# A change to a kernel

A Trainium2 kernel in raw Bass. Each change is traced through the code before it is run; then its result is given, and at the end why.

## The inputs

From the reference program:

~~~python
D_MODEL = 1024
BATCH = 1
SEQ = 512
DEPTH = 1
CTX_LEN = 256
GRID_W = 64
N_SUBLAYERS = 3
D_FF = 2816
FFN_HALF = 0.5
GLA_HEADS = 4
GLA_DK = 64
GLA_DV = 128
GLA_GATE_RANK = 16
GLA_GATE_NORMALIZER = 16.0
HGRN_HEADS = 4
HGRN_DK = 128
HGRN_DV = 128
GLA_QK = GLA_HEADS * GLA_DK
GLA_V = GLA_HEADS * GLA_DV
HGRN_K = HGRN_HEADS * HGRN_DK
HGRN_V = HGRN_HEADS * HGRN_DV
MIX_WIDTH = GLA_V + HGRN_V
IN_SPLITS = (GLA_QK, GLA_QK, GLA_V, GLA_V, GLA_GATE_RANK, GLA_GATE_RANK, HGRN_K, HGRN_K, HGRN_K, HGRN_V, HGRN_V)
IN_WIDTH = sum(IN_SPLITS)
CHUNK = 32
LN_EPS = 1e-5
NORM_EPS = 1e-6
POS_THETA = 10000.0
DN_ALPHA = (2.0 * DEPTH) ** 0.25
DN_BETA = (8.0 * DEPTH) ** -0.25
kernel_name = "hybrid_gla_hgrn2_dit_layer"
_drawn_inputs = setup_inputs
def setup_inputs(seed: int = 0) -> dict:
    key = jax.random.key(seed)
    ks = jax.random.split(key, 24)
    f32 = jnp.float32
    def w(k, shape, fan_in, scale=1.0):
        return jax.random.normal(k, shape, f32) * (scale * fan_in ** -0.5)
    def noise(k, shape, scale):
        return jax.random.normal(k, shape, f32) * scale
    n_mod = 3 * N_SUBLAYERS
    return {
        "x": jax.random.normal(ks[0], (BATCH, SEQ, D_MODEL), f32),
        "c": jax.random.normal(ks[1], (BATCH, D_MODEL), f32),
        "ctx": jax.random.normal(ks[2], (BATCH, CTX_LEN, D_MODEL), f32),
        "c_ctx": jax.random.normal(ks[3], (D_MODEL,), f32),
        "w_ada": w(ks[4], (DEPTH, D_MODEL, n_mod * D_MODEL), D_MODEL, 0.5),
        "b_ada": noise(ks[5], (DEPTH, n_mod * D_MODEL), 0.02),
        "ln_gain": 1.0 + noise(ks[6], (DEPTH, N_SUBLAYERS, D_MODEL), 0.05),
        "ln_bias": noise(ks[7], (DEPTH, N_SUBLAYERS, D_MODEL), 0.02),
        "ffn1_w_in": w(ks[8], (DEPTH, D_MODEL, 2 * D_FF), D_MODEL),
        "ffn1_w_out": w(ks[9], (DEPTH, D_FF, D_MODEL), D_FF, DN_BETA),
        "w_mix_in": w(ks[10], (DEPTH, D_MODEL, IN_WIDTH), D_MODEL),
        "gla_a2_fwd": w(ks[11], (DEPTH, GLA_GATE_RANK, GLA_QK), GLA_GATE_RANK),
        "gla_a2_bwd": w(ks[12], (DEPTH, GLA_GATE_RANK, GLA_QK), GLA_GATE_RANK),
        "gla_a_bias_fwd": noise(ks[13], (DEPTH, GLA_QK), 0.1),
        "gla_a_bias_bwd": noise(ks[14], (DEPTH, GLA_QK), 0.1),
        "hgrn_lb_logits": noise(ks[15], (2, DEPTH + 1, HGRN_K), 0.1),
        "gla_norm_gain": 1.0 + noise(ks[16], (DEPTH, GLA_DV), 0.05),
        "hgrn_norm_gain": 1.0 + noise(ks[17], (DEPTH, HGRN_DV), 0.05),
        "w_mix_out": w(ks[18], (DEPTH, MIX_WIDTH, D_MODEL), MIX_WIDTH, DN_BETA),
        "ffn2_w_in": w(ks[19], (DEPTH, D_MODEL, 2 * D_FF), D_MODEL),
        "ffn2_w_out": w(ks[20], (DEPTH, D_FF, D_MODEL), D_FF, DN_BETA),
    }
def setup_inputs(seed=0):
    import zlib
    import numpy as np
    out = dict(_drawn_inputs(seed))
    spreads = {}
    factors = {'ctx': 7.275,
     'c_ctx': 8.0,
     'b_ada': 5.222,
     'gla_a2_fwd': 3.587,
     'gla_a_bias_fwd': 8.0,
     'gla_a_bias_bwd': 8.0,
     'hgrn_lb_logits': 8.0,
     'gla_norm_gain': 8.0,
     'hgrn_norm_gain': 8.0}
    for name, (base, spread) in spreads.items():
        noise = np.random.default_rng([zlib.crc32(name.encode()), seed]).standard_normal(out[name].shape)
        drawn = base * np.exp(spread * noise) if base else spread * noise
        out[name] = jnp.asarray(drawn.astype(out[name].dtype))
    for name, factor in factors.items():
        out[name] = (out[name] * factor).astype(out[name].dtype)
    return out
~~~

## The kernel

This version passes the check below. Parts that the changes do not touch are left out, as marked.

~~~python
from contextlib import ExitStack
import concourse.bass as bass
from concourse import mybir
F32 = mybir.dt.float32
F32R = mybir.dt.float32r
I32 = mybir.dt.int32
ALU = mybir.AluOpType
ACT = mybir.ActivationFunctionType
P = 128
D = 1024
KT = D // P
FF = 2816
# ... lines 13 to 16 left out
CHUNK = 32
CPT = P // CHUNK
# ... lines 19 to 24 left out
R_BADA, R_GBIAS, R_LB, R_GAIN, R_C = 0, 72, 76, 92, 94
N_ROWS = 110
SLOT = 8 * 256
ADA_FIRST, ADA_BLOCKS, ADA_SLOTS = 8, 36, 6
ADA_SEQ = [0, 4, 1, 5, 2, 6, 3, 7] + list(range(8, ADA_BLOCKS))
# ... lines 30 to 47 left out
    jobs.extend(("V", v, ab) for v in range(2) for ab in range(2))
    jobs.append(("LR",))
    for g, (kind, _) in enumerate(GROUPS):
        jobs.extend(("mix", g, name) for name in (("q", "gate0", "k", "gate1") if kind == "G" else
                                                  ("q", "f0", "gate0", "f1")))
    jobs.extend(("early", ks) for ks in range(2))
    jobs.extend((("mo", 1, 0), ("mo", 0, 1), ("mo", 1, 1)))
    ffn("L2")
    return jobs
JOBS = weight_jobs()
JOB = {key: i for i, key in enumerate(JOBS)}
def last_out_job(key):
    tag, part, half, _ = key
    return JOB["mo", half, 1] if tag == "M" else JOB[tag, "out", part, half, len(OUT_STEPS[FFN_PARTS[tag][part]]) - 1]
L2_FIRST = JOB["L2", "in", 0, 0]
def slot_of(i):
# ... lines 64 to 69 stand in the diff
def counted(keys):
    return {key: i for i, key in enumerate(keys)}
def out_keys(tag):
    tiles = TC if tag == "C" else TL
    return [(tag, part, half, i) for part in range(len(FFN_PARTS[tag])) for half in range(2) for i in range(tiles)]
MERGED_ORDER = [(0, 0), (0, 1), (1, 0), (1, 1), (0, 2), (1, 2), (0, 3), (1, 3)]
Y = counted(out_keys("L1") + out_keys("C") + [("M", 0, half, i) for half, i in MERGED_ORDER] + out_keys("L2"))
LAST_TILE = {"L1": TL - 1, "C": TC - 1, "M": TL - 1, "L2": TL - 1}
YS = counted([key for key in Y if key[3] != LAST_TILE[key[0]]])
HID = counted([(tag, part, j) for tag in ("L1", "C", "L2") for part, n in enumerate(FFN_PARTS[tag]) for j in range(n)])
PRE = counted([("ctx", 0, i) for i in range(TC)] + [("lat", 1, i) for i in range(TL)]
              + [("ctx", 1, i) for i in range(TC)] + [("lat", 2, i) for i in range(TL)])
POST = counted([("lat", 0, i) for i in range(TL)] + [("ctx", 0, i) for i in range(TC)]
               + [("lat", s, i) for s in (1, 2) for i in range(TL)])
STAT = counted([("pre", "lat", 0, i) for i in range(TL)] + [("pre", "ctx", 0, i) for i in range(TC)]
               + [("post", "lat", 0, i) for i in range(TL)] + [("pre", "lat", 1, i) for i in range(TL)]
# ... lines 86 to 107 left out
def build(nc, t, out):
    with ExitStack() as ctx:
        def sb(name, shape, dt=F32, where=ctx):
            return where.enter_context(nc.sbuf_tensor(name, shape, dt))
        def sem(name):
            return ctx.enter_context(nc.semaphore(name))
# ... lines 114 to 118 left out
        ones = sb("ones", [P, P])
        cols = sb("cols", [P, N_ROWS])
        mods = sb("mods", [P, 72, 2])
        scale1 = sb("scale1", [P, KT, 2])
# ... lines 123 to 125 left out
        c_cols = sb("c_cols", [P, KT, CHUNK])
        quad_sum = sb("quad_sum", [P, 2])
# ... lines 128 to 136 left out
        a2 = [sb(f"a2_{d}", [32, 256]) for d in range(2)]
        dn = [sb(f"dn{d}", [P, NH]) for d in range(2)]
        fq = [sb(f"fq{d}", [P, NH]) for d in range(2)]
        fu = [sb(f"fu{d}", [P, NH]) for d in range(2)]
        em = [sb(f"em{d}", [P, 1]) for d in range(2)]
        dec = [sb(f"dec{d}", [P, TL]) for d in range(2)]
        sb("w_offset", [P, 120])
        with ExitStack() as s0:
            w_raw = [sb(f"w_raw{s}", [P, SLOT], F32, s0) for s in range(2)]
            w_hi = [sb(f"w_hi{s}", [P, SLOT], F32R, s0) for s in range(2)]
            w_lo = [sb(f"w_lo{s}", [P, SLOT], F32R, s0) for s in range(2)]
            gain_bias_b = sb("gain_bias_b", [P, 2, D], F32, s0)
            gate_b = sb("gate_b", [P, D], F32, s0)
            xn = sb("xn", [P, D], F32, s0)
            hfull0 = sb("hfull", [P, KT, P], F32, s0)
            with ExitStack() as s3:
# ... lines 153 to 159 stand in the diff
                    prow = sb("prow", [8, W], F32, s1)
                    pcol = sb("pcol", [P, W], F32, s1)
                    tri = sb("tri", [P, 2, P], F32, s1)
# ... lines 163 to 168 stand in the diff
                    between_h = [sb(f"h_full{i}", [P, KT, P], F32, s1) for i in range(1, TL)]
                    between_xn = sb("xn_other", [P, D], F32, s1)
                    between_sq = sb("x_squares", [P, D], F32, s1)
                with ExitStack() as s1:
                    hid_last = [sb(f"hid_{x}_last", [P, 11, W], F32R, s1) for x in ("hi", "lo")]
            with ExitStack() as s3:
                w_hi.append(sb("w_hi2", [P, SLOT], F32R, s3))
                sb("glu_place", [P, 2, W], F32, s3)
                w_lo.append(sb("w_lo2", [P, SLOT], F32R, s3))
        gain_b, bias_b = gain_bias_b[:, 0, :], gain_bias_b[:, 1, :]
        for block in (xc, gain_bias_b):
            ada_slots.append(block[:, :, :].rearrange("p a (b c) -> p (a b) c", c=256))
        sums = small[:, 0:3 * TL].rearrange("p (a b) -> p a b", b=3)
        mod_k = hfull0[:, :, :].rearrange("p (a b) c -> p a (b c)", a=2)
        first_row = glu[:, 0, :]
        first_xn = xn[:, :], hfull0[:, :, :].rearrange("p a b -> p (a b)")
# ... lines 185 to 194 left out
            Q = [beside[5][:, i * SEQ:(i + 1) * SEQ] for i in range(2)]
            def per_direction(d):
                return (sb(f"tail{d}", [P, TOK], F32, s2), sb(f"tail_u{d}", [P, 3 * P], F32, s2),
                        sb(f"kinv{d}", [P, SEQ], F32, s2), sb(f"qdec{d}", [P, SEQ], F32, s2),
                        sb(f"qstate{d}", [P, SEQ], F32, s2))
            set0 = per_direction(0)
            attT = [sb(f"attT{d}", [P, TL, P], F32, s2) for d in range(2)]
            ktok = sb("ktok", [P, 5, P], F32, s2)
            St = sb("state", [P, TL, P], F32, s2)
            sb("unused", [P, 256], F32, s2)
            mT = sb("mT", [P, KT, SEQ], F32, s2)
            vtok = sb("vtok", [P, TT, D], F32, s2)
            set1 = per_direction(1)
            gates = [sb(f"gate{i}", [P, SEQ], F32, s2) for i in range(4)]
            lr = sb("lr", [32, TOK], F32, s2)
            SQ = sb("squares", [P, SEQ], F32, s2)
# ... lines 211 to 218 stand in the diff
        def x_of(what, i):
            return xl[:, i, :] if what == "lat" else xc[:, i, :]
        def stat_col(what, i):
            return i if what == "lat" else TL + i
        def is_last(q):
            return q >= PRE["lat", 2, 0]
        def h_full(q):
            i = q - PRE["lat", 2, 0]
            return (between_h[i - 1] if i > 0 else hfull0)[:, :, :]
        def x_norm(q):
            return (between_xn if is_last(q) and (q - PRE["lat", 2, 0]) % 2 else xn)[:, :]
        def hidden_bank(tag, part, j):
            return 6 if (tag, part, j) == ("L2", 0, 2) else 2 * (j % 2)
        def turn_banks(q):
            if is_last(q):
                return (0, 1) if q == PRE["lat", 2, 1] else (4, 5)
            return (5, 6) if q < PRE["ctx", 1, 0] else (6, 7)
        def ada_slot(m):
            return ada_slots[m % ADA_SLOTS if m < ADA_FIRST else 0]
# ... lines 238 to 287 left out
        s_pcol = sem("position_columns_loaded")
        s_ones = sem("ones_loaded")
        s_spread = sem("row_spreader_ready")
        s_posps = sem("position_rows_spread")
        s_fxn = sem("first_tokens_normalized")
        s_fturned = sem("first_tokens_turned")
        s_xnT = sem("first_turned_tokens_taken")
        s_fada = sem("first_ada_products_done")
        s_frow = sem("first_ada_rows_taken")
        s_fpair = sem("first_ada_pair_turned")
        s_fout = sem("first_ada_pair_evacuated")
        s_hk = sem("first_h_tile_ready")
        s_loaded = [sem(f"slot{s}_loaded") for s in range(2)]
        s_hi = [sem(f"slot{s}_hi_ready") for s in range(3)]
        s_lo = [sem(f"slot{s}_lo_ready") for s in range(3)]
        s_done = [sem(f"slot{s}_products_done") for s in range(3)]
# ... lines 304 to 312 stand in the diff
        s_silu_c = sem("silu_c_ready")
        s_lbe = sem("lb_exp_ready")
        s_own = sem("vector_chain")
        s_scale = sem("scale_ready")
        s_stat = sem("stats_ready")
        s_std = sem("std_ready")
        s_xn = sem("xn_ready")
        s_turned = sem("x_turned")
        s_mod = sem("modulated")
        s_hhi = sem("h_hi_ready")
        s_fmod = sem("first_h_tile_modulated")
        s_lbd = sem("lb_differences_ready")
        s_fhi = sem("first_h_tile_hi_ready")
        s_h = sem("h_ready")
        s_gb = sem("gain_bias_loaded")
        s_gate_ps = sem("gate_rows_made")
# ... lines 329 to 412 left out
        def _(sp):
            def load(i):
# ... lines 415 to 420 left out
                if key[1:2] == ("in",):
# ... lines 422 to 425 left out
                    for u in range(2):
                        sp.dma_start(dst[:, :, u, :], src[:, :, u * FF + c0:u * FF + c0 + P]).then_inc(s_loaded[s], 16)
                        if (i, u) == (1, 0):
                            sp.dma_start(ones[:, :], t["k_ones"]).then_inc(s_ones, 16)
# ... lines 430 to 464 left out
            for m in range(ADA_SLOTS):
                sp.wait_ge(s_ada_first[m], 32 if m + ADA_SLOTS < ADA_FIRST else 16)
# ... lines 467 to 488 left out
        def _(pool):
            def ada(m):
                if m > ADA_FIRST:
                    pool.wait_ge(s_ada_done, m - ADA_FIRST)
                elif m >= ADA_SLOTS:
                    pool.wait_ge(s_fada, m + 1 - ADA_SLOTS if m < ADA_FIRST else ADA_FIRST)
                b = ADA_SEQ[m]
                pool.dma_start(ada_slot(m)[:, :, :], wad[:, :, b * 256:(b + 1) * 256]
                               ).then_inc(s_ada_first[m % ADA_SLOTS] if m < ADA_FIRST else s_ada_loaded, 16)
            def positions(i):
                pool.wait_ge(s_x[i], 16)
                pool.wait_ge(s_pcol, 16)
                nc.gpsimd.tensor_tensor(xl[:, i, W:D], xl[:, i, W:D], pcol[:, :], ALU.add).then_inc(s_pos, 1)
            nc.gpsimd.memset(c_cols[:, :, :], 0.0).then_inc(s_czero, 1)
# ... lines 503 to 505 left out
            pool.wait_ge(s_ones, 16)
            for m in range(ADA_SLOTS):
                ada(m)
# ... lines 509 to 514 left out
            for m in range(ADA_SLOTS, ADA_FIRST):
                ada(m)
# ... lines 517 to 520 left out
            nc.gpsimd.memset(smask[:, CHUNK::HALF], 1.0).then_inc(s_zero, 1)
            for m in range(ADA_FIRST, ADA_BLOCKS):
                ada(m)
# ... lines 524 to 531 left out
            def plus_one(g, name):
# ... lines 533 to 535 left out
                nc.gpsimd.tensor_scalar(buf, buf, BIG, 1.0, ALU.min, ALU.add).then_inc(s_sc, 1)
            def state_queries(g, d):
# ... lines 538 to 541 left out
                nc.gpsimd.tensor_tensor(QST[d][:, :].rearrange("p (n c) -> p n c", c=HALF),
                                        QDEC[d][:, :].rearrange("p (n c) -> p n c", c=HALF),
                                        fq[d][:, :].unsqueeze(2).to_broadcast([P, NH, HALF]), ALU.mult
# ... lines 545 to 561 left out
        def _(act):
# ... lines 563 to 575 left out
            def std_of(what, stream, s, a, b):
                act.wait_ge(s_stat, STAT[what, stream, s, b - 1] + 1)
                c = stat_col(stream, 0)
                nc.scalar.activation(std[:, c + a:c + b], mv[:, c + a:c + b, 1], ACT.Sqrt, bias=eps_ln[:, :]
                                     ).then_inc(s_std, 1)
            def centred_std(what, s, i):
                act.wait_ge(s_stat, STAT[what, "lat", s, i] + 1)
                nc.scalar.activation(between_sq[:, :], xl[:, i, :], ACT.Square, bias=mv[:, i, 0:1], scale=-1.0,
                                     accum_out=mv[:, i, 1:2]).then_inc(s_sum, 1)
                act.wait_ge(s_sum, STAT[what, "lat", s, i] - STAT["post", "lat", 1, 0] + 1)
                nc.scalar.activation(std[:, i:i + 1], mv[:, i, 1:2], ACT.Sqrt, bias=eps_ln[:, :], scale=1.0 / D
                                     ).then_inc(s_std, 1)
            def modulate(q):
# ... lines 589 to 596 left out
                for k in range(KT):
                    ins = nc.scalar.activation(h_full(q)[:, k, :], ps[:, turn_banks(q)[k // 4], (k % 4) * P:(k % 4 + 1) * P],
                                               ACT.Identity, bias=mods[:, (3 * s + 1) * KT + k, v:v + 1],
                                               scale=scale1[:, k, v:v + 1])
# ... lines 601 to 660 left out
            nc.scalar.activation(c_cols[:, :, 0:2].rearrange("p k v -> p v k"),
                                 cols[:, R_C:R_C + 16].rearrange("p (v k) -> p v k", v=2), ACT.Silu
                                 ).then_inc(s_silu_c, 1)
# ... lines 664 to 681 left out
            for pair in range(4):
                act.wait_ge(s_scale, pair + 1)
                for k in (2 * pair, 2 * pair + 1):
                    if k >= 2:
                        act.wait_ge(s_hk, k - 1)
                    nc.scalar.activation(mod_k[:, k % 2, :], xnT[:, k, :], ACT.Identity, bias=mods[:, KT + k, 0:1],
                                         scale=scale1[:, k, 0:1]).then_inc(s_fmod, 1)
# ... lines 689 to 737 left out
            def gla_abs(g, d):
                act.wait_ge(s_z, Z[g, d] + 1)
                act.wait_ge(s_ld, n2(g, d) - 1)
                bias = cols[:, R_GBIAS + 2 * d + g:R_GBIAS + 2 * d + g + 1]
                nc.scalar.activation(X0[:, CTX:TOK], ps[:, 0, :], ACT.Abs, bias=bias)
                nc.scalar.activation(X0[:, 0:CTX], ps[:, 1, 0:CTX], ACT.Abs, bias=bias).then_inc(s_abs, 1)
            def gla_log(g, d):
# ... lines 745 to 747 left out
                nc.scalar.activation(X0, X0, ACT.Ln, bias=1.0).then_inc(s_lz, 1)
            def decays(g, d):
# ... lines 750 to 758 left out
                mid = (CHUNK - 1) if d == 0 else (SEQ - CHUNK)
# ... lines 760 to 774 left out
            def inverse_rms(g):
                for hd, _, _ in heads_of(g):
                    act.wait_ge(s_ms, hd + 1)
                    nc.scalar.activation(squares_of(hd), ps[:, ms_bank(g, hd), :], ACT.Ln, bias=eps_rms[:, :],
# ... lines 779 to 913 left out
                std_of("post", "lat", 2, i, i + 1)
        @block.vector
        def _(dve):
            own = [0]
            def link(ins):
                own[0] += 1
                ins.then_inc(s_own, 1)
                dve.wait_ge(s_own, own[0])
            def wait_done(i):
                dve.wait_ge(s_done[slot_of(i)], USES[i] + 1)
            def split_lo(i):
                if i >= len(JOBS):
                    return
                s, n = slot_of(i), USES[i]
                raw, hi, lo = weights(i)
                dve.wait_ge(s_hi[s], n + 1)
# ... lines 930 to 943 stand in the diff
                    ins = nc.vector.bn_stats(stats[:, 6 * h:6 * h + 6], x[:, h * W:(h + 1) * W])
                link(ins)
                nc.vector.bn_aggr(mv[:, c, :], stats[:, :]).then_inc(s_stat, 1)
                dve.wait_ge(s_stat, STAT[what, stream, s, i] + 1)
            def half_statistics(i, h):
                dve.wait_ge(s_yev, Y["L2", 1, h, i] + 1)
                ins = nc.vector.bn_stats(last_stats[:, i, 6 * h:6 * h + 6], xl[:, i, h * W:(h + 1) * W])
                if h:
                    link(ins)
                    nc.vector.bn_aggr(mv[:, i, :], last_stats[:, i, :]).then_inc(s_stat, 1)
                    dve.wait_ge(s_stat, STAT["post", "lat", 2, i] + 1)
            def reciprocal_std(what, stream, s, i):
                c = stat_col(stream, i)
                dve.wait_ge(s_std, STD[what, stream, s, i])
                link(nc.vector.reciprocal(rstd[:, c:c + 1], std[:, c:c + 1]))
            def normalize(stream, s, i):
# ... lines 960 to 965 left out
                nc.vector.tensor_scalar(x_norm(q), x, mv[:, c, 0:1], rstd[:, c:c + 1], ALU.subtract, ALU.mult
# ... lines 967 to 971 left out
            def post_center(stream, s, i):
                c, x = stat_col(stream, i), x_of(stream, i)
                dve.wait_ge(s_gb, 32 * (s + 1))
                link(nc.vector.scalar_tensor_tensor(out=x, in0=x, scalar=mv[:, c, 0:1], in1=gain_b[:, :],
                                                    op0=ALU.subtract, op1=ALU.mult))
            def post_scale(stream, s, i):
                c, x = stat_col(stream, i), x_of(stream, i)
                reciprocal_std("post", stream, s, i)
                nc.vector.scalar_tensor_tensor(out=x, in0=x, scalar=rstd[:, c:c + 1], in1=bias_b[:, :],
                                               op0=ALU.mult, op1=ALU.add).then_inc(s_xnew, 1)
                dve.wait_ge(s_xnew, POST[stream, s, i] + 1)
            def add_output(key, gate):
# ... lines 984 to 991 left out
                link(nc.vector.tensor_tensor(bank, bank, gate_b[:, half * W:(half + 1) * W], ALU.mult))
                if tag == "M":
                    ins = nc.vector.scalar_tensor_tensor(out=x, in0=x, scalar=ALPHA, in1=bank, op0=ALU.mult, op1=ALU.add,
                                                         accum_out=sums[:, i, half:half + 1])
                elif part == 0:
                    ins = nc.vector.scalar_tensor_tensor(out=x, in0=x, scalar=ALPHA, in1=bank, op0=ALU.mult, op1=ALU.add)
                else:
                    ins = nc.vector.tensor_tensor(x, x, bank, ALU.add)
                ins.then_inc(s_yev, 1)
            def post_mean(i):
                dve.wait_ge(s_yev, Y["M", 0, 1, i] + 1)
                nc.vector.tensor_scalar(mv[:, i, 0:1], sums[:, i, 0:1], sums[:, i, 1:2], 1.0 / D, ALU.add, ALU.mult
                                        ).then_inc(s_stat, 1)
            def post_norm(i):
                reciprocal_std("post", "lat", 1, i)
                post_center("lat", 1, i)
                nc.vector.scalar_tensor_tensor(out=xl[:, i, :], in0=xl[:, i, :], scalar=rstd[:, i:i + 1], in1=bias_b[:, :],
                                               op0=ALU.mult, op1=ALU.add, accum_out=sums[:, i, 2:3]).then_inc(s_xnew, 1)
                dve.wait_ge(s_xnew, POST["lat", 1, i] + 1)
                nc.vector.tensor_scalar(mv[:, i, 0:1], sums[:, i, 2:3], 1.0 / D, None, ALU.mult).then_inc(s_stat, 1)
            def scale_of(s):
                dve.wait_ge(s_ada_out, (0, 12, 24)[s])
                dve.wait_ge(s_mod, (0, PRE["ctx", 0, TC - 1] + 1, PRE["ctx", 1, TC - 1] + 1)[s])
                nc.vector.tensor_scalar(scale1[:, :, :], mods[:, 24 * s:24 * s + 8, :], 1.0, None,
                                        ALU.add).then_inc(s_scale, 1)
            def ffn(tag, gate):
                c0, n = tokens_of(tag)
                hid_hi, hid_lo = hidden_of(tag)
                tiles_out = TC if tag == "C" else TL
                b = 0
# ... lines 1022 to 1029 stand in the diff
                        dve.wait_ge(s_silu, idx + 1)
                        hf = glu[:, j % 2, 0:n]
                        nc.vector.tensor_tensor(hf, ps[:, hidden_bank(tag, part, j) + 1, 0:n], hf, ALU.mult).then_inc(s_hf, 1)
                        dve.wait_ge(s_hidhi, idx + 1)
# ... lines 1034 to 1048 stand in the diff
                                    if (tag, part, half) == ("L2", 1, 0):
                                        half_statistics(tile, 0)
                                    if (tag, part, half) == ("L2", 1, 1):
                                        half_statistics(tile, 1)
                                        post_center("lat", 2, tile)
# ... lines 1054 to 1061 stand in the diff
                    if b == 3:
                        dve.wait_ge(s_ctx, 32)
                        for i in range(TC):
                            statistics("pre", "ctx", 0, i)
                    if b == 4:
                        normalize("ctx", 0, 0)
                    if b == 5:
                        low_part(PRE["ctx", 0, 0])
                        normalize("ctx", 0, 1)
                    if b == 6:
                        low_part(PRE["ctx", 0, 1])
                if tag == "C":
                    if 1 <= b <= 4:
                        if b == 1:
                            dve.wait_ge(s_yev, Y["L1", 1, 1, TL - 1] + 1)
                        statistics("post", "lat", 0, b - 1)
# ... lines 1078 to 1089 left out
            nc.vector.tensor_copy(spread.rearrange("p (a b) -> p a b", b=64),
                                  ident[0:8, 0:8].unsqueeze(2).to_broadcast([8, 8, 64])).then_inc(s_spread, 1)
            def first_statistics(i):
                dve.wait_ge(s_x[i], 16)
                dve.wait_ge(s_posps, i + 1)
                link(nc.vector.tensor_tensor(xl[:, i, 0:W], ps[:, i, :], xl[:, i, 0:W], ALU.add))
                dve.wait_ge(s_pos, i + 1)
                statistics("pre", "lat", 0, i)
            def first_normalize(i):
# ... lines 1099 to 1101 left out
                nc.vector.tensor_scalar(first_xn[i % 2], xl[:, i, :], mv[:, i, 0:1], rstd[:, i:i + 1], ALU.subtract, ALU.mult
                                        ).then_inc(s_fxn, 1)
            def first_modulation(pair):
# ... lines 1105 to 1111 left out
                dst = mods[:, 0:16, :].rearrange("p (u b j) v -> p u b j v", u=2, b=4)[:, :, pair, :, :]
                bias = cols[:, 0:16].rearrange("p (u b j) -> p u b j", u=2, b=4)[:, :, pair, :]
                nc.vector.tensor_tensor(dst, first_ada_ps, bias.unsqueeze(3).to_broadcast([P, 2, 2, 2]), ALU.add
                                        ).then_inc(s_fout, 1)
                dve.wait_ge(s_fout, pair + 1)
                nc.vector.tensor_scalar(scale1[:, 2 * pair:2 * pair + 2, :], mods[:, 2 * pair:2 * pair + 2, :], 1.0, None,
                                        ALU.add).then_inc(s_scale, 1)
# ... lines 1119 to 1124 left out
            nc.vector.tensor_copy(cols[:, :], cols_ps).then_inc(s_cols, 1)
# ... lines 1126 to 1131 left out
            link(nc.vector.tensor_tensor(quad_sum[:, :], ident[:, 0:2], ident[:, CHUNK:CHUNK + 2], ALU.add))
            link(nc.vector.tensor_tensor(quad_sum[:, :], quad_sum[:, :], ident[:, 2 * CHUNK:2 * CHUNK + 2], ALU.add))
            nc.vector.tensor_tensor(quad_sum[:, :], quad_sum[:, :], ident[:, 3 * CHUNK:3 * CHUNK + 2],
                                    ALU.add).then_inc(s_quad, 1)
# ... lines 1136 to 1142 left out
            lg = cols[:, R_LB:R_LB + 16].rearrange("p (d l h) -> p d l h", d=2, l=2)
# ... lines 1144 to 1148 left out
            dve.wait_ge(s_ones, 16)
            for d in range(2):
                src, dst = (ident[:, :], tri[:, d, :]) if d == 0 else (ident[:, ::-1], tri[:, d, ::-1])
                ins = nc.vector.tensor_tensor_scan(dst, ones[:, :], src, 0.0, ALU.mult, ALU.add)
# ... lines 1153 to 1155 left out
            link(nc.vector.tensor_tensor(lb1[:, :, :], ex[:, :, 0, :], ex[:, :, 1, :], ALU.add))
            link(nc.vector.reciprocal(lb1[:, :, :], lb1[:, :, :]))
            link(nc.vector.tensor_tensor(lb[:, :, :], ex[:, :, 0, :], lb1[:, :, :], ALU.mult))
            link(nc.vector.tensor_scalar(lb1[:, :, :], lb[:, :, :], -1.0, 1.0, ALU.mult, ALU.add))
# ... lines 1160 to 1175 left out
            def forget_plus_one(g, d):
                dve.wait_ge(s_e, FG[g, d] + 1)
                nc.vector.tensor_scalar(X0, X0, BIG, 1.0, ALU.min, ALU.add).then_inc(s_e1, 1)
            def forget(g, d):
                n = GROUPS[g][1]
                dve.wait_ge(s_sig, FG[g, d] + 1)
                nc.vector.tensor_scalar(X0, X0, lb1[:, d, n:n + 1], lb[:, d, n:n + 1], ALU.mult, ALU.add).then_inc(s_f, 1)
                dve.wait_ge(s_f, FG[g, d] + 1)
                dve.wait_ge(s_tail, n2(g, d) - 1)
                nc.vector.tensor_scalar(K, X0, -1.0, 1.0, ALU.mult, ALU.add).then_inc(s_kf, 1)
            def gla_min(g, d):
                dve.wait_ge(s_abs, Z[g, d] + 1)
                dve.wait_ge(s_tail, n2(g, d) - 1)
                bias = cols[:, R_GBIAS + 2 * d + g:R_GBIAS + 2 * d + g + 1]
                nc.vector.tensor_scalar(EX[:, CTX:TOK], ps[:, 0, :], bias, 0.0, ALU.add, ALU.min)
                nc.vector.tensor_scalar(EX[:, 0:CTX], ps[:, 1, 0:CTX], bias, 0.0, ALU.add, ALU.min).then_inc(s_zm, 1)
# ... lines 1192 to 1196 left out
            def scans(g, d):
# ... lines 1198 to 1204 left out
                nc.vector.tensor_tensor_scan(bx, smask[:, :], lx, 0.0, ALU.mult, ALU.add)
                one = ones[:, 0:1].to_broadcast([P, CTX - 1])
                src, dst = (L[:, 1:CTX][:, ::-1], CS[0][:, 0:CTX - 1][:, ::-1]) if d == 0 else (L[:, 0:CTX - 1], CS[1][:, 1:CTX])
                nc.vector.tensor_tensor_scan(dst, one, src, 0.0, ALU.mult, ALU.add).then_inc(s_scan, 1)
                dve.wait_ge(s_scan, n2(g, d))
                b3, c3 = (x.rearrange("p (n c) -> p n c", c=HALF) for x in (B, C))
                mid, edge = (CHUNK - 1, HALF - 1) if d == 0 else (CHUNK, 0)
                nc.vector.tensor_tensor(c3, b3, b3[:, :, mid:mid + 1].to_broadcast([P, NH, HALF]), ALU.subtract
# ... lines 1213 to 1215 left out
                link(nc.vector.tensor_tensor(dn[d][:, here], c3[:, here, edge], b3[:, there, mid], ALU.add))
                dve.wait_ge(s_tail, n2(g, d) - 1)
                nc.vector.tensor_tensor(EX[:, CTX:TOK].rearrange("p (n c) -> p n c", c=HALF),
                                        dn[d][:, :].unsqueeze(2).to_broadcast([P, NH, HALF]), c3, ALU.subtract
                                        ).then_inc(s_df, 1)
            def decayed(g, d):
                dve.wait_ge(s_q, g + 1)
                dve.wait_ge(s_eq, n2(g, d))
                nc.vector.tensor_tensor(QDEC[d][:, :], Q[g % 2], QDEC[d][:, :], ALU.mult).then_inc(s_qdec, 1)
# ... lines 1225 to 1229 left out
                nc.vector.tensor_tensor(KINV[d][:, :], K[:, CTX:TOK], KINV[d][:, :], ALU.mult).then_inc(s_kinv, 1)
            def tails(g, d):
                dve.wait_ge(s_ex, n2(g, d))
                nc.vector.tensor_tensor(TAIL[d][:, :], K, EX, ALU.mult).then_inc(s_tail, 1)
                dve.wait_ge(s_fac, n2(g, d))
                nc.vector.tensor_tensor(dec[d][:, :], fq[d][:, second_half(d)], fu[d][:, first_half(d)], ALU.mult
# ... lines 1236 to 1238 left out
                nc.vector.tensor_tensor(TAILU[d][:, :].rearrange("p (n c) -> p n c", c=HALF),
                                        TAILX[d][:, a * HALF:(a + 6) * HALF].rearrange("p (n c) -> p n c", c=HALF),
                                        fu[d][:, a:a + 6].unsqueeze(2).to_broadcast([P, 6, HALF]), ALU.mult
                                        ).then_inc(s_tailu, 1)
            def mask(g, d, hd):
# ... lines 1244 to 1251 left out
                nc.vector.copy_predicated(attT[d][:, :, :], amask[:, d, :].unsqueeze(1).to_broadcast([P, TL, P]),
                                          ps[:, att_bank(g, hd), :].rearrange("p (a b) -> p a b", b=P)).then_inc(s_am, 1)
            def states(g, d):
# ... lines 1255 to 1257 left out
                for step in range(TL):
                    u = ps[:, 5, step * P:(step + 1) * P]
                    if step == 0:
                        ins = nc.vector.tensor_scalar(St[:, 0, :], u, em[d][:, 0:1], None, ALU.mult)
                    else:
                        tile = order(d)[step - 1]
                        ins = nc.vector.scalar_tensor_tensor(out=St[:, step, :], in0=St[:, step - 1, :],
                                                             scalar=dec[d][:, tile:tile + 1], in1=u,
                                                             op0=ALU.mult, op1=ALU.add)
# ... lines 1267 to 1269 left out
            def merged(g):
                gcol = R_GAIN if GROUPS[g][0] == "G" else R_GAIN + 1
                for hd, _, _ in heads_of(g):
                    dve.wait_ge(s_rinv, hd + 1)
                    sq = mT[:, KT - 1, :] if hd in (1, 3) else SQ[:, :]
                    nc.vector.scalar_tensor_tensor(out=mT[:, hd, :], in0=ps[:, o_bank(g, hd), :],
                                                   scalar=cols[:, gcol:gcol + 1], in1=sq, op0=ALU.mult, op1=ALU.mult
# ... lines 1277 to 1279 left out
                    nc.vector.tensor_tensor(mT[:, hd, :], mT[:, hd, :], gates[hd % 4][:, :], ALU.mult).then_inc(s_m, 1)
            def hgrn_q(g):
                dve.wait_ge(s_ss, SILU[g, "q"] + 1)
                nc.vector.scalar_tensor_tensor(out=Q[g % 2], in0=Q[g % 2], scalar=128.0 ** -0.5, in1=ps[:, 2, :],
                                               op0=ALU.mult, op1=ALU.mult).then_inc(s_q, 1)
            def head_gate(g, name):
                buf = silu_buffer(g, name)
                dve.wait_ge(s_ss, SILU[g, name] + 1)
                nc.vector.tensor_tensor(buf, buf, ps[:, 2, :], ALU.mult).then_inc(s_gv, 1)
# ... lines 1289 to 1409 left out
            normalize("lat", 2, 3)
            low_part(PRE["lat", 2, 2])
            low_part(PRE["lat", 2, 3])
            ffn("L2", ("lat", 2))
        @block.tensor
        def _(pe):
            def product(dst, s_high, s_low, m_high, m_low, start, stop):
                nc.tensor.matmul(dst, s_low, m_high, start=start, stop=False)
                nc.tensor.matmul(dst, s_high, m_low, start=False, stop=False)
                return nc.tensor.matmul(dst, s_high, m_high, start=False, stop=stop)
            def ready(i):
                pe.wait_ge(s_lo[slot_of(i)], USES[i] + 1)
            def project(i, width, c, m, cells, k0=0, k1=KT):
                hi, lo = (x.rearrange("p (k c) -> p k c", c=width) for x in weights(i)[1:])
                for bank, a, n, off in cells:
                    for k in range(k0, k1):
# ... lines 1426 to 1447 stand in the diff
                if q and q != PRE["lat", 2, 1]:
                    pe.wait_ge(s_mod, q)
                for k in range(KT):
                    ins = nc.tensor.transpose(ps[:, turn_banks(q)[k // 4], (k % 4) * P:(k % 4 + 1) * P],
                                              x_norm(q)[:, k * P:(k + 1) * P], ident[:, :])
                ins.then_inc(s_turned, 1)
            def gate_rows(n, blocks):
                s, v = ((0, 0), (0, 1), (1, 0), (2, 0))[n]
                pe.wait_ge(s_ada_out, blocks - ADA_FIRST)
                b = (5, 5, 4, 6)[n]
                for k in range(KT):
                    column = mods[:, (3 * s + 2) * KT + k, v:v + 1].to_broadcast([P, P])
                    ins = nc.tensor.matmul(ps[:, b + k // 4, (k % 4) * P:(k % 4 + 1) * P], column, ident[:, :],
                                           start=True, stop=True)
                ins.then_inc(s_gate_ps, 1)
            def hidden_free(tag, part, j):
                idx = HID[tag, part, j]
                if (tag, part) == ("L2", 0) and j <= 2:
                    pe.wait_ge(s_hf, idx - j)
                    pe.wait_ge(s_yev, Y[(("M", 0, 0, 1), ("M", 0, 0, 3), ("M", 0, 1, 3))[j]] + 1)
                    return
                if j >= 2:
                    pe.wait_ge(s_hf, idx - 1)
                    return
                pe.wait_ge(s_hf, idx - j)
                pe.wait_ge(s_yev, Y[tag, part, 0, 0] if j else max(Y[tag, part, 0, 0] - TL, 0))
            def hidden(tag, part, j, a, n, last=True):
                i = JOB[tag, "in", part, j]
                c0 = tokens_of(tag)[0]
                ready(i)
# ... lines 1478 to 1485 stand in the diff
                    ins.then_inc(s_done[slot_of(i)], 1)
            def out_half(tag, part, half, b):
                tiles = FFN_PARTS[tag][part]
                hid_hi, hid_lo = hidden_of(tag)
                base = HID[tag, part, 0]
                steps = len(OUT_STEPS[tiles])
                n_tiles = TC if tag == "C" else TL
                for s in range(steps):
                    i = JOB[tag, "out", part, half, s]
                    k0, kk = out_k(tag, part, s)
                    hi, lo = (x.rearrange("p (k c) -> p k c", c=W) for x in weights(i)[1:])
                    ready(i)
                    for tile in range(n_tiles):
                        if s == 0:
                            if half == 0:
                                pe.wait_ge(s_hf, base + (tiles if y_bank((tag, part, 0, tile)) in
                                                         (2 * ((tiles - 1) % 2), 2 * ((tiles - 1) % 2) + 1) else tiles - 1))
                            else:
                                pe.wait_ge(s_hf, base + tiles)
                                if tag != "C":
                                    pe.wait_ge(s_yev, Y[tag, part, 1, 0] - (3 if tile == 3 else 4))
                                    if tag == "L1" and part == 0 and tile == 0:
                                        pe.wait_ge(s_gate, 1)
                                    if tag == "L2" and part == 0 and tile == 2:
                                        pe.wait_ge(s_gate, 4)
                        for k in range(kk):
                            pe.wait_ge(s_hid, base + k0 + k + 1)
                            c = slice(tile * P, (tile + 1) * P)
                            ins = product(ps[:, y_bank((tag, part, half, tile)), :], hid_hi[:, k0 + k, c],
                                          hid_lo[:, k0 + k, c], hi[:, k, :], lo[:, k, :],
                                          k0 + k == 0, k0 + k == tiles - 1)
                        if tile == n_tiles - 1:
# ... lines 1518 to 1525 stand in the diff
                    b += 1
                return b
            def last_half():
                part, half = 1, 1
                tiles = FFN_PARTS["L2"][part]
                base = HID["L2", part, 0]
                hid_hi, hid_lo = hid_last
                pe.wait_ge(s_hid, base + tiles)
                for s, tile in LAST_ORDER:
                    i = JOB["L2", "out", part, half, s]
                    k0, kk = out_k("L2", part, s)
                    hi, lo = (x.rearrange("p (k c) -> p k c", c=W) for x in weights(i)[1:])
                    ready(i)
                    if s == 0:
                        pe.wait_ge(s_yev, Y["L2", part, 1, 0] - (3 if tile == 3 else 4))
# ... lines 1541 to 1578 left out
            def first_ada(m):
# ... lines 1580 to 1582 left out
                for k in range(KT):
                    q0 = (k % CPT) * CHUNK
                    ins = nc.tensor.matmul(first_row_ps[m % 2][q0:q0 + CHUNK, :], c_cols[:, k, :], ada_slot(m)[:, k, :],
                                           start=k < CPT, stop=k >= KT - CPT)
                ins.then_inc(s_fada, 1)
            def first_pair_turn(pair):
# ... lines 1589 to 1592 left out
                for u in range(2):
                    for j in range(2):
                        c = 256 * u + j * P
                        ins = nc.tensor.matmul(first_ada_ps[:, u, j, :], first_row[:, c:c + P], quad_sum[:, :],
# ... lines 1597 to 1628 left out
            pe.wait_ge(s_silu_c, 1)
# ... lines 1630 to 1805 left out
            def mean_squares(g):
                for hd, _, _ in heads_of(g):
# ... lines 1808 to 1811 left out
                    nc.tensor.matmul(ps[:, ms_bank(g, hd), :], ones[:, :], sq, start=True, stop=True).then_inc(s_ms, 1)
# ... lines 1813 to 1934 left out
def constants():
    import numpy as np
    j, i = np.meshgrid(np.arange(P), np.arange(P), indexing="ij")
    same = j // CHUNK == i // CHUNK
    prow, pcol = position_rows()
    starts = np.where(np.arange(TOK) % CHUNK == 0, 0.0, 1.0)
    return {
        "k_ident": np.eye(P, dtype=np.float32),
        "k_ones": np.ones((P, P), np.float32),
        "k_cmask": (j[:, 0:1] // CHUNK == np.arange(CPT)[None, :]).astype(np.float32),
# ... lines 1945 to 1969 left out
~~~

## The check

Each version is built for the chip and then run in the instruction-level simulator with its race detector on. The run must end, and the outputs must be finite and agree with the reference within bounds. A version can fail by a data race, a semaphore race, a deadlock, NaN or inf, wrong values, a read of memory that it has not written, or a refusal by the build. The simulator fills memory that was never written with NaN and refuses most reads of bytes that still belong to an earlier tile.

## Change 1, to the kernel above

~~~diff
--- before.py
+++ after.py
@@ -64,6 +64,8 @@
     return i % 2 if i < L2_FIRST else (2, L2_FIRST % 2, (L2_FIRST + 1) % 2)[(i - L2_FIRST) % 3]
 USES = [sum(slot_of(j) == slot_of(i) for j in range(i)) for i in range(len(JOBS))]
 L1_JOBS = [i for i, key in enumerate(JOBS) if key[0] == "L1"]
+def vectors_of(m):
+    return 2 if m < 20 else 1
 def ada_of(i):
     m = ADA_FIRST + i - 2
     return m if i in L1_JOBS and ADA_FIRST <= m < ADA_BLOCKS else None
@@ -153,7 +155,6 @@
                 xc = sb("xc", [P, TC, D], F32, s3)
                 glu = sb("glu", [P, 2, W], F32, s3)
                 ada_block = sb("ada_block", [P, KT, 256], F32, s3)
-                ada_row = sb("ada_row", [P, 256], F32, s3)
                 with ExitStack() as s1:
                     ada_slots = [ada_block] + [sb(f"ada_block{i}", [P, KT, 256], F32, s1) for i in range(1, 4)]
                     rows = sb("rows", [P, P], F32, s1)
@@ -163,6 +164,7 @@
                     xnT = sb("xnT", [P, KT, SEQ], F32, s1)
                 with ExitStack() as s1:
                     hid_lat = [sb(f"hid_{x}_lat", [P, 11, W], F32R, s1) for x in ("hi", "lo")]
+                    ada_sum = sb("ada_sum", [P, 2, 256], F32, s1)
                 with ExitStack() as s1:
                     hid_ctx = [sb(f"hid_{x}_ctx", [P, 22, CTX], F32R, s1) for x in ("hi", "lo")]
                 with ExitStack() as s1:
@@ -211,8 +213,7 @@
         TAIL, TAILU, KINV, QDEC, QST = zip(set0, set1)
         TAILX = [TAIL[d][:, CTX:TOK] for d in range(2)]
         ps = ctx.enter_context(nc.psum_tensor("ps", [P, 8, W], F32))
-        ada_row_ps = ps[:, 7, 0:256]
-        ada_ps = ps[:, 7, 256:260].rearrange("p (a b) -> p a b", b=2)
+        ada_ps = ps[:, 7, 256:264].rearrange("p (a b c) -> p a b c", a=2, b=2)
         first_row_ps = [ps[:, b, 0:256] for b in (7, 4)]
         first_ada_ps = ps[:, 5, 0:8].rearrange("p (u a b) -> p u a b", u=2, b=2)
         cols_ps = ps[:, 4, 256:256 + N_ROWS]
@@ -304,9 +305,8 @@
         s_sum = sem("centred_squares_summed")
         s_ada_first = [sem(f"ada_slot{i}_loaded") for i in range(ADA_SLOTS)]
         s_ada_loaded = sem("ada_loaded")
-        s_ada_done = sem("ada_products_done")
+        s_ada_done = sem("ada_sums_ready")
         s_ada_out = sem("ada_evacuated")
-        s_ada_row = sem("ada_rows_taken")
         s_ada_turned = sem("ada_rows_turned")
         s_cols_ps = sem("cols_turned")
         s_cols = sem("cols_ready")
@@ -930,14 +930,29 @@
                 if waits_for_tails(i):
                     dve.wait_ge(s_tailu, n2(len(GROUPS) - 1, 1))
                 nc.vector.tensor_tensor(lo, raw, hi.bitcast(F32), ALU.subtract).then_inc(s_lo[s], 1)
-            def ada_take(m):
-                dve.wait_ge(s_ada_done, m + 1 - ADA_FIRST)
-                nc.vector.tensor_copy(ada_row[:, :], ada_row_ps).then_inc(s_ada_row, 1)
+            def ada_sums(m):
+                dve.wait_ge(s_ada_loaded, 16 * (m - ADA_FIRST + 1))
+                dve.wait_ge(s_silu_c, 1)
+                n = vectors_of(m)
+                for k in range(KT):
+                    for v in range(n):
+                        acc, c = ada_sum[:, v, :], c_cols[:, k, v:v + 1]
+                        if k == 0:
+                            ins = nc.vector.tensor_scalar(acc, ada_block[:, k, :], c, None, ALU.mult)
+                        else:
+                            dve.wait_ge(s_own, own[0] + 1 - n)
+                            ins = nc.vector.scalar_tensor_tensor(out=acc, in0=ada_block[:, k, :], scalar=c, in1=acc,
+                                                                 op0=ALU.mult, op1=ALU.add)
+                        if k < KT - 1:
+                            own[0] += 1
+                            ins.then_inc(s_own, 1)
+                ins.then_inc(s_ada_done, 1)
             def ada_out(m):
                 dve.wait_ge(s_ada_turned, m + 1 - ADA_FIRST)
-                b = ADA_SEQ[m]
-                bias = cols[:, 2 * b:2 * b + 2].unsqueeze(2).to_broadcast([P, 2, 2])
-                nc.vector.tensor_tensor(mods[:, 2 * b:2 * b + 2, :], ada_ps, bias, ALU.add).then_inc(s_ada_out, 1)
+                b, n = ADA_SEQ[m], vectors_of(m)
+                bias = cols[:, 2 * b:2 * b + 2].unsqueeze(2).to_broadcast([P, 2, n])
+                nc.vector.tensor_tensor(mods[:, 2 * b:2 * b + 2, 0:n], ada_ps[:, :, 0:n, 0], bias, ALU.add
+                                        ).then_inc(s_ada_out, 1)
             def statistics(what, stream, s, i):
                 x, c = x_of(stream, i), stat_col(stream, i)
                 for h in range(2):
@@ -1022,8 +1037,6 @@
                 for part, tiles in enumerate(FFN_PARTS[tag]):
                     for j in range(tiles):
                         i, idx = JOB[tag, "in", part, j], HID[tag, part, j]
-                        if ada_of(i) is not None:
-                            ada_out(ada_of(i))
                         if i != L2_FIRST:
                             split_lo(i + 2)
                         wait_done(i)
@@ -1034,15 +1047,15 @@
                         nc.vector.tensor_tensor(hid_lo[:, j, :], hf, hid_hi[:, j, :].bitcast(F32), ALU.subtract
                                                 ).then_inc(s_hid, 1)
                         between(tag, b)
+                        if ada_of(i) is not None:
+                            ada_out(ada_of(i))
                         if ada_of(i + 1) is not None:
-                            ada_take(ada_of(i + 1))
+                            ada_sums(ada_of(i + 1))
                         b += 1
                     for half in range(2):
                         steps = len(OUT_STEPS[tiles])
                         for s in range(steps):
                             i = JOB[tag, "out", part, half, s]
-                            if ada_of(i) is not None:
-                                ada_out(ada_of(i))
                             if s == steps - 1:
                                 for tile in range(tiles_out):
                                     add_output((tag, part, half, tile), gate)
@@ -1054,8 +1067,10 @@
                                         post_scale("lat", 2, tile)
                             split_lo(i + 2)
                             between(tag, b)
+                            if ada_of(i) is not None:
+                                ada_out(ada_of(i))
                             if ada_of(i + 1) is not None:
-                                ada_take(ada_of(i + 1))
+                                ada_sums(ada_of(i + 1))
                             b += 1
             def between(tag, b):
                 if tag == "L1":
@@ -1426,22 +1441,15 @@
                         ins = product(ps[0:m, bank, off:off + n], hi[:, k, c:c + m], lo[:, k, c:c + m],
                                       h_hi[:, k, a:a + n], h_lo[:, k, a:a + n], k == 0, k == KT - 1)
                 return ins
-            def ada(m):
-                pe.wait_ge(s_ada_loaded, 16 * (m - ADA_FIRST + 1))
-                if m > ADA_FIRST:
-                    pe.wait_ge(s_ada_out, m - ADA_FIRST)
-                else:
+            def ada_turn(m):
+                pe.wait_ge(s_ada_done, m + 1 - ADA_FIRST)
+                if m == ADA_FIRST:
                     pe.wait_ge(s_frow, ADA_FIRST)
-                for k in range(KT):
-                    q0 = (k % CPT) * CHUNK
-                    ins = nc.tensor.matmul(ada_row_ps[q0:q0 + CHUNK, :], c_cols[:, k, :], ada_slot(m)[:, k, :],
-                                           start=k < CPT, stop=k >= KT - CPT)
-                ins.then_inc(s_ada_done, 1)
-            def ada_turn(m):
-                pe.wait_ge(s_ada_row, m + 1 - ADA_FIRST)
-                for j in range(2):
-                    ins = nc.tensor.matmul(ada_ps[:, j, :], ada_row[:, j * P:(j + 1) * P], quad_sum[:, :],
-                                           start=True, stop=True)
+                    pe.wait_ge(s_ones, 16)
+                for v in range(vectors_of(m)):
+                    for j in range(2):
+                        ins = nc.tensor.matmul(ada_ps[:, j, v, :], ada_sum[:, v, j * P:(j + 1) * P], ones[:, 0:2],
+                                               start=True, stop=True)
                 ins.then_inc(s_ada_turned, 1)
             def turn(q):
                 pe.wait_ge(s_xn, q + 1)
@@ -1478,8 +1486,6 @@
                 hidden_free(tag, part, j)
                 for u in range(2):
                     ins = project(i, 256, u * P, P, [(hidden_bank(tag, part, j) + u, c0 + a, n, a)])
-                    if u == 0 and ada_of(i) is not None:
-                        ada(ada_of(i))
                 if ada_of(i) is not None:
                     ada_turn(ada_of(i))
                 if last:
@@ -1518,8 +1524,6 @@
                             ins.then_inc(s_done[slot_of(i)], 1)
                         elif s == steps - 1:
                             ins.then_inc(s_y, 1)
-                        if tile == 1 and ada_of(i) is not None:
-                            ada(ada_of(i))
                     if ada_of(i) is not None:
                         ada_turn(ada_of(i))
                     between(tag, b)
~~~

### Trace

1. The hunks in order.
 - `vectors_of(m)` is new: 2 below m=20, else 1.
 - `ada_row` (1024 B) is removed.
 - `ada_sum` [P,2,256] is added after `hid_lat`.
 - `ada_row_ps` is removed; `ada_ps` becomes eight columns, 256:264, of PSUM bank 7.
 - `s_ada_done` now comes from the vector engine; `s_ada_row` is removed.
 - `ada_take` becomes `ada_sums`, and `ada_out` writes only `0:n`.
 - The calls in `ffn` move to after `between`.
 - On the tensor engine `ada` goes, and `ada_turn` multiplies `ada_sum` by `ones[:, 0:2]`.
 - The `ada` calls in `hidden` and `out_half` are removed.

2. Space. The first inner scope as printed is 24576 + 512 + 2048 + 2048 + 1024 + 16384 = 46592 B. Before the change it stood 1024 B higher, so its top was 47616 B above the end of `ada_block`. The second scope is now 45056 + 2048 = 47104 B. The peak drops by 512 B, so space is not the trouble.

3. Does the shift of 1024 B break a hand-made overlap? `w_hi2`, `glu_place` and `w_lo2` lie over `xc`, `glu` and `ada_block`, which do not move. `between_h`, `xn_other`, `x_squares` and the hidden tiles move down 1024 B. The start of the mixer scope is left out, so their exact overlap with `mT` cannot be settled.

4. Does `ada_sum` land on live bytes? Relative to the scope start it occupies 45056 to 47104, and `xnT` occupies 30208 to 46592, so the end of `xnT[:, 7, :]` is shared. The first write is `ada_sums(8)`, called after job 1's `hid_lo`. By then the vector engine has waited on `s_silu` and `s_hidhi` for that hidden tile, whose products need all of h, which was made from `xnT`. The overlap is ordered. `hid_ctx` ends at 45056, below `ada_sum`.

5. Loads of `ada_block`. For m=8 the pool waits for `s_fada` at 8. For m=9 it waits for `s_ada_done` at 1, now the last vector instruction of block 8. The v=0 instruction of k=7 has no increment, but it precedes the incrementing one on a strict FIFO engine. For m=35 the wait is 27, reached by the sums of m=34. The counts agree: one increment per block, 28 in all.

6. Turning. `ada_turn(8)` waits for `s_ada_done` 1, `s_frow` 8 and `s_ones` 16. `ada_sum` as stationary [128,128] against ones [128,2] sums over partitions and gives two equal columns per (j, v); `ada_out` takes column 0. `ada_ps[:, :, 0:n, 0]` has shape [P,2,n], as do the bias and the target. Each matmul starts and stops by itself, so the cleared bits of bank 7 harm no open sum of this group. `ada_turn(m+1)` waits for sums that the vector engine issues after `ada_out(m)`, on its FIFO queue. That orders the reuse of `ada_ps`.

7. Waiting cycle? For i=2 the tensor engine needs `ada_sums(8)`, issued after job 1's hidden work. That work needs only job 1's products and the loads. At job 2 the vector engine runs its hidden work first, then `ada_out(8)`. The hidden work waits for `s_done`, whose increment follows the turn, and the turn needs only the earlier sums. No cycle appears in the printed lines.

8. The accumulation chain, with n=2 and `own[0]` = X at entry. At k=0, v=0 increments to X+1 and v=1 to X+2. At k=1, v=0 waits for X+2+1-2 = X+1, its own predecessor, and increments to X+3. Then v=1 waits for X+2, again its predecessor. A middle trip, k=4: v=0 waits for X+7 and v=1 for X+8, both right. At k=6 the increments are X+13 for v=0 and X+14 for v=1.

9. Last trip, k=7. v=0 waits for X+14+1-2 = X+13, which is right. The guard `if k < KT - 1` then skips `own[0] += 1`, so `own[0]` stays X+14. v=1 again evaluates `own[0] + 1 - n` = X+13. Its input `in1=acc` is `ada_sum[:, 1, :]`, written by k=6, v=1, whose completion is X+14. Does anything else cover it? Between the two stand only k=7, v=0, which touches `ada_sum[:, 0, :]`, and waits for X+13. No line waits for X+14.

10. Does queue order close it? The Trainium skill's page "VectorE: DVE Perf Modes" says the drain does not make a same-engine read-after-write safe, and that the semaphore or an intervening op removed the measured stale read. One op does intervene, so silicon may well give the right numbers. The detector, though, has to find an ordering edge, and the kernel's `link` exists to supply it. This pair has none. With n=1 the wait is `own[0]`, and k=7 waits for k=6, so only m=8 to 19 are open.

11. Remaining place: which v=1 columns of `mods` are now missing? Blocks 20 to 35 write only v=0, which is rows 40 to 71. Context modulation at s=1 needs rows 24 to 39, blocks 12 to 19, which have both. `gate_rows` with v=1 uses rows 16 to 23, which are written. But `scale_of(2)` reads `mods[:, 48:56, :]`, both vectors, and the v=1 half of blocks 24 to 27 is no longer written by any printed line. An earlier fill could stand in a left-out part. Otherwise it is a read of unwritten bytes into `scale1[:, :, 1]`, which the latent L2 pass does not use for its result. It comes much later than step 9.

12. Weighing. The unordered read of `ada_sum[:, 1, :]` occurs at the very first `ada_sums(8)`, on every schedule, early in L1. The unwritten half of `mods` is second, reached only before L2. The forecast is a race report on `ada_sum` between the k=6 and k=7 instructions of v=1.

Verdict before the run: it fails with a data race (chance of passing: 9 in 100).

### Result

The version failed with a data race.

~~~text
RaceCondition: Single-core race (core 0)
READ(ada_sum) without proper synchronization with prior op WRITE(ada_sum) which is DVE instruction #85, but this READ is only synchronized with DVE instructions through #84.
Prior Instruction I-2383 : DVE TensorScalarPtr wait:S[vector_chain]>=32 out=[dt.float32@ada_sum_set+256:[[512, 128], [1, 256]]] in=[dt.float32@ada_block_set+1536:[[2048, 128], [1, 256]], dt.float32@c_cols_set+193:[[256, 128], [1, 1]], dt.float32@ada_sum_set+256:[[512, 128], [1, 256]]] op0=AluOpType.mult reverse0=False op1=AluOpType.add reverse1=False apply_transpose=False is_tensor_scalar_addr=False is_scalar_tensor_tensor=True is_tensor_tensor_scan=False negate_second_output=False  update:S[vector_chain]++1
Current Instruction I-2387 : DVE TensorScalarPtr wait:S[vector_chain]>=33 out=[dt.float32@ada_sum_set+256:[[512, 128], [1, 256]]] in=[dt.float32@ada_block_set+1792:[[2048, 128], [1, 256]], dt.float32@c_cols_set+225:[[256, 128], [1, 1]], dt.float32@ada_sum_set+256:[[512, 128], [1, 256]]] op0=AluOpType.mult reverse0=False op1=AluOpType.add reverse1=False apply_transpose=False is_tensor_scalar_addr=False is_scalar_tensor_tensor=True is_tensor_tensor_scan=False negate_second_output=False  update:S[ada_sums_ready]++1
~~~

## Trying a fix

Step 9 found it. With X = 20, I-2383 is k=6, v=1, waiting for X+12 = 32 and completing 34. I-2387 is k=7, v=1, waiting for 33, which covers #84, not #85. Step 11's unwritten v=1 half, read by `scale_of(2)`, is mended too.

~~~diff
--- before.py
+++ after.py
@@ -941,5 +941,5 @@
                             ins = nc.vector.tensor_scalar(acc, ada_block[:, k, :], c, None, ALU.mult)
                         else:
-                            dve.wait_ge(s_own, own[0] + 1 - n)
+                            dve.wait_ge(s_own, own[0] + 1 - n + (v if k == KT - 1 else 0))
                             ins = nc.vector.scalar_tensor_tensor(out=acc, in0=ada_block[:, k, :], scalar=c, in1=acc,
                                                                  op0=ALU.mult, op1=ALU.add)
@@ -1028,5 +1028,6 @@
                 dve.wait_ge(s_ada_out, (0, 12, 24)[s])
                 dve.wait_ge(s_mod, (0, PRE["ctx", 0, TC - 1] + 1, PRE["ctx", 1, TC - 1] + 1)[s])
-                nc.vector.tensor_scalar(scale1[:, :, :], mods[:, 24 * s:24 * s + 8, :], 1.0, None,
+                n = vectors_of(12 * s)
+                nc.vector.tensor_scalar(scale1[:, :, 0:n], mods[:, 24 * s:24 * s + 8, 0:n], 1.0, None,
                                         ALU.add).then_inc(s_scale, 1)
             def ffn(tag, gate):
~~~

At k=7 the waits become X+13 for v=0 and X+14 for v=1, each its own predecessor; both counts are already issued, so nothing can block. With n=1 the wait is unchanged. `scale_of(2)` now touches only the written vector, and `scale_of(1)` still takes both. Increment counts and space stay equal. The risk left is a fault in the moved calls or the 1024 B shift, which rests on left-out lines. Chance of passing: 76 in 100.

The patched version passed the check.

The run confirms that the patched version passes the whole check; it was not run on a chip. The new term cures the fault for the check: k=7, v=1 now waits for its producer, as on the trips before. No overlap beyond that edge and no part of the change is given up. The `scale_of` hunk was not tested alone; "unwritten v=1 half" is likely only, since left-out lines could fill it. The printed lines show no other place to mend.

## Why change 1 failed

In this check, a vector-engine read of what an earlier vector instruction wrote needs a wait that covers that instruction, or an explicit drain between the two; the message shows the missing order for this pair. Before the change, `ada` let the tensor engine form these sums in PSUM, and `ada_take` copied them out only after `s_ada_done`, so no chain of vector instructions read back its own result.

The Trainium skill's page "VectorE: DVE Perf Modes" agrees that the drain does not make read-after-write safe. It also measured that one intervening DVE op removes the stale read, and k=7, v=0 is such an op. A chip therefore likely gives right sums, though this exact form is not run.

On a chip. Only the checker objects to this; by the code and the pages no harm to the result on a chip follows (not run).

The trace in hindsight. The forecast was right, and step 9 decided it. Two steps are wrong in a detail. Step 1 says that the calls in `ffn` move to after `between`, but only the `ada_out` calls move: `ada_take` stood after `between` already, and `ada_sums` takes its place. Step 7 says that the `s_done` increment follows the turn, but in `hidden` the name `ins` still holds the last matmul of `project`, so that product, issued before `ada_turn`, carries the increment. Step 7's finding of no cycle stands without it. Steps 3, 4 and 11 lean on left-out lines: the mixer scope, how h was made from `xnT`, and any earlier fill of `mods`. The result settles step 10's doubt: the checker does not accept the intervening instruction as order. The possible second fault of step 11, `scale_of(2)` reading the v=1 half of `mods`, was not reached in the failing version, which stopped first. The patched version avoids that read, since it takes only `0:n` with n = `vectors_of(24)` = 1 for s=2, so no run shows whether the read would have failed.

To carry over. Where interleaved chains share one counter and the wait is a fixed distance behind it, run the last trip for each chain: an instruction left out of the count shifts the wait of the one after it.
